# A change to a kernel

A Trainium2 kernel in Tile. Each change is traced through the code before it is run; then its result is given, and at the end why.

## The inputs

From the reference program:

~~~python
D_MODEL = 2048
BATCH = 1
SEQ = 256
DEPTH = 1
CHUNK = 64
GLA_HEADS = 4
GLA_V = D_MODEL // 2
GLA_DV = GLA_V // GLA_HEADS
GLA_DK = GLA_DV // 2
GLA_QK = GLA_HEADS * GLA_DK
GLA_LOWRANK = 16
GLA_TAU = 16.0
CONV_WIDTH = D_MODEL // 2
CONV_K = 3
D_FF = 11 * D_MODEL // 4
EPS = 1e-6
SPLITS = (GLA_QK, GLA_QK, GLA_V, GLA_V, GLA_LOWRANK,
          CONV_WIDTH, CONV_WIDTH, CONV_WIDTH, D_MODEL, D_MODEL)
N_IN = sum(SPLITS)
kernel_name = "hybrid_gla_shortconv_convffn_adaln"
_drawn_inputs = setup_inputs
def setup_inputs(seed: int = 0) -> dict:
    key = jax.random.key(seed)
    ks = jax.random.split(key, 16)
    nrm = lambda k, shape, scale: jax.random.normal(k, shape, jnp.float32) * scale
    return {
        "x": nrm(ks[0], (BATCH, SEQ, D_MODEL), 1.0),
        "c": nrm(ks[1], (BATCH, D_MODEL), 1.0),
        "w_ada": nrm(ks[2], (DEPTH, D_MODEL, 6 * D_MODEL), 0.5 * D_MODEL ** -0.5),
        "b_ada": nrm(ks[3], (DEPTH, 6 * D_MODEL), 0.01),
        "norm_g": 1.0 + nrm(ks[4], (DEPTH, 4, D_MODEL), 0.05),
        "w_in": nrm(ks[5], (DEPTH, D_MODEL, N_IN), D_MODEL ** -0.5),
        "w_a2": nrm(ks[6], (DEPTH, GLA_LOWRANK, GLA_QK), GLA_LOWRANK ** -0.5),
        "b_a2": nrm(ks[7], (DEPTH, GLA_QK), 0.1),
        "gla_norm_g": 1.0 + nrm(ks[8], (DEPTH, GLA_DV), 0.05),
        "w_out_gla": nrm(ks[9], (DEPTH, GLA_V, D_MODEL), GLA_V ** -0.5),
        "conv_mix_w": nrm(ks[10], (DEPTH, CONV_K, CONV_WIDTH), 0.5),
        "w_out_conv": nrm(ks[11], (DEPTH, CONV_WIDTH, D_MODEL), CONV_WIDTH ** -0.5),
        "w_o": nrm(ks[12], (DEPTH, D_MODEL, D_MODEL), D_MODEL ** -0.5),
        "w_up": nrm(ks[13], (DEPTH, D_MODEL, 2 * D_FF), D_MODEL ** -0.5),
        "ffn_conv_w": nrm(ks[14], (DEPTH, CONV_K, D_FF), 0.5),
        "w_down": nrm(ks[15], (DEPTH, D_FF, D_MODEL), D_FF ** -0.5),
    }
def setup_inputs(seed=0):
    import zlib
    import numpy as np
    out = dict(_drawn_inputs(seed))
    spreads = {}
    factors = {'b_ada': 3.39, 'b_a2': 7.13, 'gla_norm_g': 7.474}
    for name, (base, spread) in spreads.items():
        noise = np.random.default_rng([zlib.crc32(name.encode()), seed]).standard_normal(out[name].shape)
        drawn = base * np.exp(spread * noise) if base else spread * noise
        out[name] = __import__('jax').numpy.asarray(drawn.astype(out[name].dtype))
    for name, factor in factors.items():
        out[name] = (out[name] * factor).astype(out[name].dtype)
    return out
~~~

## The kernel

This version passes the check below.

~~~python
from contextlib import ExitStack
import concourse.bass as bass
import concourse.tile as tile
from concourse import mybir
from concourse.masks import make_identity, make_lower_triangular
from concourse._compat import with_exitstack
F32 = mybir.dt.float32
F32R = mybir.dt.float32r
AF = mybir.ActivationFunctionType
ALU = mybir.AluOpType
AX = mybir.AxisListType
PSUM = bass.MemoryType.PSUM
P = 128
T = 256
D = 2048
KD = D // P
H = 4
DK = 128
DV = 256
LR = 16
CW = 1024
FF = 5632
NFF = FF // P
EPS = 1e-6
TAU = 16.0
KT = 2
NC = 512
C_Q, C_K, C_V, C_R, C_LR = 0, 512, 1024, 2048, 3072
C_CB, C_CC, C_CX = 3088, 4112, 5136
C_GA, C_GB = 6160, 8208
RAW_BUFS, SPLIT_BUFS = 6, 3
LOOK_SPLIT, LOOK_DMA = 3, 7
T1 = 4
LAG = 4
HOLD = 3
KEEP = 1
SLICES = [(0, 4), (4, 8), (8, 12), (12, 16)]
BURST, SPARE, AFTER, DELAY = 0, 3, 1, 2
ON_PE = {(0, k) for k in (9, 11, 13)}
@with_exitstack
def hybrid_layer(ctx, tc, x, c, w_ada, b_ada, norm_g, w_in, w_a2, b_a2, gla_norm_g,
                 w_out_gla, conv_mix_w, w_out_conv, w_o, w_up, ffn_conv_w, w_down, out):
    nc = tc.nc
    pool = ctx.enter_context(tc.tile_pool(name="sb", bufs=1))
    psum = ctx.enter_context(tc.tile_pool(name="ps", bufs=1, space=PSUM))
    count = [0]
    def sb(shape, tag, bufs=1, dt=F32):
        count[0] += 1
        return pool.tile(list(shape), dt, tag=tag, bufs=bufs, name=f"{tag}_{count[0]}")
    def mm_banks():
        count[0] += 1
        return psum.tile([P, 2, 512], F32, tag="mm", bufs=3, name=f"mm_{count[0]}")
    def sm_bank():
        count[0] += 1
        return psum.tile([P, 512], F32, tag="sm", bufs=2, name=f"sm_{count[0]}")
    def t2(cols=512):
        return sb([P, cols], "t2", 4)
    def t1(cols=T):
        return sb([P, cols], "t1", T1)
    def f(ap):
        return ap.bitcast(F32)
    ident = sb([P, P], "ident")
    make_identity(nc, ident)
    ones = sb([P, P], "ones")
    nc.vector.memset(ones, 1.0)
    eps = sb([P, 1], "eps")
    nc.vector.memset(eps, EPS)
    tri = sb([P, P], "tri")
    make_lower_triangular(nc, tri, 1.0, diag=False)
    nc.gpsimd.memset(tri[64:128, 0:64], 0.0)
    sel = sb([P, 32], "sel")
    nc.vector.reduce_sum(sel, ident.rearrange("p (q m) -> p m q", q=4), axis=AX.X)
    sel2 = sb([P, 2, 32], "sel2")
    nc.gpsimd.memset(sel2, 0.0)
    for i in range(2):
        nc.vector.tensor_copy(sel2[64 * i:64 * i + 64, i, :], sel[64 * i:64 * i + 64, :])
    x_tok = sb([P, 2, D], "XF")
    v_c = t2(P)
    nc.sync.dma_start(v_c[0:16, :], c.rearrange("b (r p) -> (b r) p", p=P))
    for s in range(2):
        nc.sync.dma_start(x_tok[:, s, :], x[0, s * P:(s + 1) * P, :])
    v_1 = t2(P)
    nc.scalar.dma_start(v_1[0:96, :], b_ada.rearrange("l (r p) -> (l r) p", p=P))
    v_2 = t2(P)
    nc.scalar.dma_start(v_2[0:64, :], norm_g.rearrange("l n (r p) -> (l n r) p", p=P))
    nc.scalar.dma_start(v_2[64:88, :], conv_mix_w.rearrange("l k (r p) -> (l k r) p", p=P))
    nc.scalar.dma_start(v_2[88:90, :], gla_norm_g.rearrange("l (r p) -> (l r) p", p=P))
    def to_cols(src, rows, tag):
        ps = sm_bank()
        nc.tensor.transpose(ps[:, 0:rows], src, ident[0:rows, 0:rows])
        t = sb([P, rows], tag)
        nc.vector.tensor_copy(t, ps[:, 0:rows])
        return t
    c_col = to_cols(v_c[0:16, :], 16, "ccol")
    sil = sb([P, KD], "sil")
    nc.scalar.activation(sil, c_col, AF.Sigmoid)
    nc.vector.tensor_mul(sil, sil, c_col)
    b_col = to_cols(v_1[0:96, :], 96, "bcol")
    p_col = to_cols(v_2[0:90, :], 90, "pcol")
    ng = lambda i: p_col[:, 16 * i:16 * (i + 1)]
    cw = lambda k, j: p_col[:, 64 + 8 * k + j:64 + 8 * k + j + 1]
    gln = lambda i: p_col[:, 88 + i:89 + i]
    f_col = sb([P, 132], "fcol")
    w_lr_raw = sb([P, KD, LR], "lrraw")
    w_a2b = sb([2 * LR + 1, 512], "wa2")
    fw = lambda k, j: f_col[:, NFF * k + j:NFF * k + j + 1]
    def rstd(src, n):
        r = sb([P, 2], "rs2", 2)
        nc.scalar.activation(r, src, AF.Sqrt, scale=1.0 / n, bias=eps)
        nc.vector.reciprocal(r, r)
        ps = sm_bank()
        for s in range(2):
            dg = t1(P)
            nc.vector.tensor_scalar_mul(dg, ident, r[:, s:s + 1])
            nc.tensor.matmul(ps[:, s * P:(s + 1) * P], ones, dg, start=True, stop=True)
        return ps[:, 0:T]
    def warm(func):
        nc.scalar.activation(sb([P, 1], "warm", 2), eps, func)
    def over(row, n):
        return row.rearrange("p (o t) -> p o t", o=1).to_broadcast([P, n, T])
    ssq = sb([P, 2], "ssq")
    for s in range(2):
        junk = sb([P, D], "g8", 5)
        nc.scalar.activation(junk, x_tok[:, s, :], AF.Square, accum_out=ssq[:, s:s + 1])
    r0 = sb([P, 2], "r0")
    xn = sb([P, KD, T], "B")
    for s in range(2):
        r = r0[:, s:s + 1]
        nc.scalar.activation(r, ssq[:, s:s + 1], AF.Sqrt, scale=1.0 / D, bias=eps)
        nc.vector.reciprocal(r, r)
        xt = sb([P, D], "g8", 5)
        nc.vector.tensor_scalar_mul(xt, x_tok[:, s, :], r)
        for q in range(4):
            ps = sm_bank()
            for a in range(4):
                nc.tensor.transpose(ps[:, a * P:(a + 1) * P], xt[:, (4 * q + a) * P:(4 * q + a + 1) * P], ident)
            nc.scalar.copy(xn[:, 4 * q:4 * q + 4, s * P:(s + 1) * P], ps.rearrange("p (a t) -> p a t", a=4))
    h_hi = sb([P, KD, T + 2], "H1", 1, F32R)
    h_lo = sb([P, KD, T], "H2", 1, F32R)
    mod1 = sb([P, 2, KD], "mod1")
    bmod1 = sb([P, 2, KD], "bmod1")
    nc.vector.tensor_copy(bmod1[:, 0, :], b_col[:, 0:16])
    nc.vector.tensor_scalar_add(bmod1[:, 1, :], b_col[:, 16:32], 1.0)
    acc_s, cols_s = {}, {}
    folded = []
    def fold(acc):
        n = acc.shape[-1]
        tr = sb([P, CW], "raw", RAW_BUFS)[:, 0:n]
        nc.vector.transpose(tr, acc)
        part = sb([P, 32], "fold", 4)[:, 0:n // 32]
        folded.append(nc.vector.reduce_sum(part, tr.rearrange("p (b j) -> p b j", j=32), axis=AX.X).ins)
        return part.rearrange("p (c r) -> p r c", r=4)
    def fold_cols(ps, part, first, last):
        for r in range(4):
            nc.tensor.matmul(ps[32 * r:32 * r + 32, 0:part.shape[-1]], sel, part[:, r, :],
                             start=first, stop=last, skip_group_check=True)
    def sum_cols(s, lhs, rhs):
        a, b = SLICES[s]
        n = b - a
        first = s not in cols_s
        if first:
            cols_s[s] = sm_bank()
        for j in range(2):
            for q in range(n):
                nc.tensor.matmul(cols_s[s][:, n * j + q:n * j + q + 1], lhs[:, j, q * P:(q + 1) * P], rhs,
                                 start=first and j == 0 and q == 0, stop=False, skip_group_check=True)
    def make_h(s):
        with tc.high_priority():
            make_h_(s)
    def make_h_(s):
        a, b = SLICES[s]
        n = b - a
        first = s not in cols_s
        ps = sm_bank() if first else cols_s.pop(s)
        fold_cols(ps, acc_s.pop(s), first, True)
        m = mod1[:, :, a:b]
        nc.vector.tensor_add(m, ps[:, 0:2 * n].rearrange("p (j q) -> p j q", j=2), bmod1[:, :, a:b])
        nc.vector.tensor_mul(m[:, 1, :], m[:, 1, :], ng(0)[:, a:b])
        for k in range(a, b):
            scale, bias = mod1[:, 1, k:k + 1], mod1[:, 0, k:k + 1]
            h = t1()
            if s == 0:
                nc.scalar.activation(h_hi[:, k, 0:T], xn[:, k, :], AF.Identity, scale=scale, bias=bias)
                nc.vector.tensor_scalar(h, xn[:, k, :], scale, bias, op0=ALU.mult, op1=ALU.add)
            else:
                nc.scalar.activation(h, xn[:, k, :], AF.Identity, scale=scale, bias=bias)
                nc.scalar.copy(h_hi[:, k, 0:T], h)
            sub = nc.vector.tensor_sub(h_lo[:, k, :], h, f(h_hi[:, k, 0:T]))
            if k == 1:
                folded.append(sub.ins)
    class Chunk:
        def __init__(self, group, k0):
            self.g, self.k0 = group, k0
        def dma(self):
            g = self.g
            self.raw = sb([P, KT, NC], "raw", RAW_BUFS)
            r = g.row0 + self.k0 * P
            nc.sync.dma_start(
                self.raw, g.w[r:r + KT * P, g.n0:g.n0 + NC].rearrange("(t p) n -> p t n", p=P))
        def split(self):
            self.hi = sb([P, KT, NC], "whi", SPLIT_BUFS, F32R)
            nc.scalar.copy(self.hi, self.raw)
            self.lo = sb([P, KT, NC], "wlo", SPLIT_BUFS, F32R)
            nc.vector.tensor_sub(self.lo, self.raw, f(self.hi))
        def mm(self):
            self.g.mm(self)
    class Feat:
        def __init__(self, w, n0, kts, hi, lo, post, row0=0, pair=True, cols=T, segs=None, per=4, apart=False):
            self.w, self.n0, self.kts, self.hi, self.lo = w, n0, kts, hi, lo
            self.post, self.row0, self.pair, self.cols = post, row0, pair, cols
            self.segs, self.per, self.apart = segs or [(0, kts)], per, apart
        def chunks(self):
            return [Chunk(self, k) for k in range(0, self.kts, KT)]
        def mm(self, ch):
            seg = [i for i, (a, b) in enumerate(self.segs) if a <= ch.k0 < b][0]
            first, last = ch.k0 == self.segs[seg][0], ch.k0 + KT == self.segs[seg][1]
            if first:
                self.ps = [mm_banks() for _ in range(1 if self.pair and not self.apart else 2)]
            for j in range(4):
                if self.apart:
                    dst = self.ps[j // 2][:, 0, (j % 2) * T:(j % 2 + 1) * T]
                elif self.pair:
                    dst = self.ps[0][:, j // 2, (j % 2) * T:(j % 2 + 1) * T]
                else:
                    dst = self.ps[j // 2][:, j % 2, 0:self.cols]
                first_in_bank = first and (j % 2 == 0 or not self.pair)
                for t in range(KT):
                    k = ch.k0 + t
                    n = slice(j * P, (j + 1) * P)
                    end = last and t == KT - 1
                    for i, (w, m, cols) in enumerate((
                        (ch.hi, self.hi, self.cols), (ch.hi, self.lo, T), (ch.lo, self.hi, self.cols))):
                        nc.tensor.matmul(
                            dst[:, 0:cols], w[:, t, n], m(k, cols),
                            start=first_in_bank and t == 0 and i == 0, stop=end and i == 2,
                            skip_group_check=True)
                if last and (not self.pair or self.apart) and j % 2:
                    ps = self.ps[j // 2]
                    self.post(j - 1, tiles(ps[:, 0, :]) if self.apart else ps)
            if last and self.pair and not self.apart:
                v = self.ps[0].rearrange("p b (a t) -> p (b a) t", a=2)
                for j in range(0, 4, self.per):
                    if len(self.segs) > 1:
                        self.post(j, v[:, j:j + self.per, :], seg)
                    else:
                        self.post(j, v[:, j:j + self.per, :])
    class Tok:
        def __init__(self, w, n0, kts, hi, lo, post, row0=0, segs=None, tail=False):
            self.w, self.n0, self.kts, self.hi, self.lo = w, n0, kts, hi, lo
            self.post, self.row0, self.tail = post, row0, tail
            self.segs = segs or [(0, kts)]
            self.held = []
        def chunks(self):
            return [Chunk(self, k) for k in range(0, self.kts, KT)]
        def mm(self, ch):
            seg = [i for i, (a, b) in enumerate(self.segs) if a <= ch.k0 < b][0]
            first, last = ch.k0 == self.segs[seg][0], ch.k0 + KT == self.segs[seg][1]
            if first:
                self.ps = mm_banks()
                self.out = [mm_banks()[:, 0, :] if self.tail and s else self.ps[:, s, :] for s in range(2)]
            self.held.append((ch, first, last))
            if self.tail and self.kts - HOLD * KT <= ch.k0 and not last:
                return
            for s in range(2):
                for c, first, last in self.held:
                    for t in range(KT):
                        k = c.k0 + t
                        for i, (m, w) in enumerate(((self.hi, c.hi), (self.hi, c.lo), (self.lo, c.hi))):
                            nc.tensor.matmul(
                                self.out[s], m(k, T)[:, s * P:(s + 1) * P], w[:, t, :],
                                start=first and t == 0 and i == 0,
                                stop=last and t == KT - 1 and i == 2)
                if last and self.tail:
                    self.post(s, self.out[s])
            self.held = []
            if last and not self.tail:
                if len(self.segs) > 1:
                    self.post(self.ps, seg)
                else:
                    self.post(self.ps)
    class Gemv:
        def __init__(self, mod, half, k, done):
            self.c0, self.k, self.done = mod * D + half * CW, k, done
            self.state = None
        def dma(self):
            self.raw = sb([P, CW], "raw", RAW_BUFS)
            nc.sync.dma_start(self.raw, w_ada[0, self.k * P:(self.k + 1) * P, self.c0:self.c0 + CW])
        def split(self):
            if self.k == 0:
                gemv_acc[self.c0] = sb([P, CW], "acc", 1)
                nc.vector.tensor_scalar_mul(gemv_acc[self.c0], self.raw, sil[:, 0:1])
            else:
                a = gemv_acc[self.c0]
                nc.vector.scalar_tensor_tensor(
                    a, self.raw, sil[:, self.k:self.k + 1], a, op0=ALU.mult, op1=ALU.add)
            if self.k == KD - 1:
                self.done(gemv_acc.pop(self.c0))
        def mm(self):
            pass
    class Ada:
        def __init__(self, s, k):
            self.s, self.k = s, k
            a, b = SLICES[s]
            self.c0, self.n = a * P, (b - a) * P
        def dma(self):
            self.raw = sb([P, 2, self.n], "raw", RAW_BUFS)
            for j in range(2):
                nc.sync.dma_start(self.raw[:, j, :], w_ada[0, self.k * P:(self.k + 1) * P,
                                                           j * D + self.c0:j * D + self.c0 + self.n])
        def split(self):
            s, k = self.s, self.k
            if (s, k) not in ON_PE:
                sc = sil[:, k:k + 1]
                if s not in acc_s:
                    acc_s[s] = sb([P, 2, self.n], "c4", 2)
                    nc.vector.tensor_scalar_mul(acc_s[s], self.raw, sc)
                else:
                    a = acc_s[s]
                    nc.vector.scalar_tensor_tensor(a, self.raw, sc, a, op0=ALU.mult, op1=ALU.add)
            if k == KD - 1:
                with tc.high_priority():
                    acc_s[s] = fold(acc_s[s].rearrange("p j n -> p (j n)"))
        def mm(self):
            s = self.s
            if (s, self.k) in ON_PE:
                sum_cols(s, self.raw, sil[:, self.k:self.k + 1])
            if self.k == KD - 1:
                hooks.setdefault(pos[2] + (DELAY if s else 0), []).append(lambda: make_h(s))
    def run_all(g):
        for _ in g:
            pass
    gemv_acc = {}
    stream = []
    hooks = {}
    pos = [0, 0, 0]
    def pump(n_mm, look_dma=LOOK_DMA, each=None):
        for _ in range(n_mm):
            i = pos[2]
            ch = stream[i]
            while pos[0] < min(len(stream), i + 1 + look_dma) and pos[0] < pos[1] + RAW_BUFS:
                stream[pos[0]].dma()
                pos[0] += 1
            while pos[1] < min(len(stream), i + 1 + LOOK_SPLIT, KD + 1 if i < KD else len(stream)):
                if pos[1] >= pos[0]:
                    stream[pos[0]].dma()
                    pos[0] += 1
                if KD <= pos[1] < KD + AFTER:
                    with tc.issue_after(folded[min(pos[1] - KD, 1)]):
                        stream[pos[1]].split()
                else:
                    stream[pos[1]].split()
                pos[1] += 1
            stream[i].mm()
            for g in hooks.pop(i, ()):
                g()
            pos[2] += 1
            if each and isinstance(ch, Chunk):
                each()
    hh = lambda k, n: h_hi[:, k, 0:n]
    hl = lambda k, n: h_lo[:, k, 0:n]
    win = w_in[0]
    cc_t = {}
    yb = {}
    def post_cc(g):
        def post(j, v):
            cc_t[g] = sb([P, 2, 4, T], "g8", 5)
            nc.scalar.copy(cc_t[g][:, 0], v)
        return post
    def conv(dst, pt, w):
        for a in range(2):
            nc.scalar.mul(dst[:, a, :], pt[:, a, 0:T], w(0, a))
            for i in (1, 2):
                nc.vector.scalar_tensor_tensor(dst[:, a, :], pt[:, a, i:T + i], w(i, a), dst[:, a, :],
                                               op0=ALU.mult, op1=ALU.add)
    def padded():
        pt = sb([P, 2, T + 2], "pt", 2)
        nc.gpsimd.memset(pt[:, :, 0:2], 0.0)
        return pt
    def post_cx(g):
        def post(j, v):
            pt = padded()
            nc.vector.tensor_mul(pt[:, :, 2:], v, cc_t[g][:, 0, j:j + 2, :])
            conv(cc_t[g][:, 1, j:j + 2, :], pt, lambda i, a: cw(i, 4 * g + j + a))
        return post
    def split_pair(hi, lo, src):
        copy = nc.scalar.copy(hi, src)
        nc.vector.tensor_sub(lo, src, f(hi))
        return copy.ins
    def tiles(t, n=2):
        return t.rearrange("p (a t) -> p a t", a=n)
    def post_cb(g):
        def post(j, v):
            if not yb:
                yb["t"] = sb([P, 2, 8, T], "B", 1, F32R)
            t = tiles(t2())
            nc.vector.tensor_mul(t, v, cc_t[g][:, 1, j:j + 2, :])
            k = 4 * g + j
            split_pair(yb["t"][:, 0, k:k + 2, :], yb["t"][:, 1, k:k + 2, :], t)
        return post
    gb_t, ga_t = {}, {}
    def gather(d, ps, seg, scale=None):
        if seg == 0:
            if scale is None:
                nc.scalar.copy(d, ps)
            else:
                nc.scalar.mul(d, ps, scale)
        elif scale is None:
            nc.vector.tensor_add(d, ps, d)
        else:
            nc.vector.scalar_tensor_tensor(d, ps, scale, d, op0=ALU.mult, op1=ALU.add)
    def post_gb(g):
        def post(j, v, seg=0):
            if not gb_t:
                gb_t["t"] = sb([P, KD, T], "A")
            gather(gb_t["t"][:, 4 * g + j:4 * g + j + 4, :], v, seg)
        return post
    def post_yb(g):
        def post(j, v):
            u = gb_t["t"][:, 4 * g + j:4 * g + j + 4, :]
            nc.vector.tensor_mul(u, v, u)
        return post
    qk, vt, sr, og = {}, {}, {}, {}
    def post_q(j, v, seg):
        if not qk:
            qk["t"] = sb([P, 2, 1024], "g8", 5)
        gather(tiles(qk["t"][:, 0], 4), v, seg, DK ** -0.5)
    def post_k(ps, seg):
        gather(qk["t"][:, 1].rearrange("p (s n) -> p s n", s=2), ps, seg)
    def post_v(g):
        def post(ps, seg):
            if not vt:
                vt["t"] = sb([P, 2, CW], "g8", 5)
            gather(vt["t"][:, :, g * 512:(g + 1) * 512], ps, seg)
        return post
    def post_r(g):
        def post(j, v, seg):
            if not sr:
                sr["t"] = sb([P, 8, T], "g8", 5)
            gather(sr["t"][:, 4 * g + j:4 * g + j + 4, :], v, seg)
        return post
    def gates():
        for g in range(4):
            d = gb_t["t"][:, 4 * g:4 * g + 4, :]
            nc.scalar.activation(d, d, AF.Sigmoid)
            yield
        for j in range(4):
            d = sr["t"][:, 2 * j:2 * j + 2, :]
            t = t2()
            tv = t.rearrange("p (a t) -> p a t", a=2)
            nc.scalar.activation(tv, d, AF.Sigmoid)
            nc.vector.tensor_mul(d, d, tv)
            yield
    def post_ga(g):
        def post(j, v):
            if not ga_t:
                ga_t["t"] = sb([P, KD, T], "B")
            nc.scalar.copy(ga_t["t"][:, 4 * g + j:4 * g + j + 4, :], v)
        return post
    dtot = sb([P, 16], "dtot")
    def gla_gates():
        yield from gates()
        w2 = sb([P, KD, 2 * LR], "t2", 4, F32R)
        nc.scalar.copy(w2[:, :, 0:LR], w_lr_raw)
        nc.vector.tensor_sub(w2[:, :, LR:], w_lr_raw, f(w2[:, :, 0:LR]))
        yield
        ps = sm_bank()
        for k in range(KD):
            nc.tensor.matmul(ps[0:2 * LR, 0:T], w2[:, k, :], hh(k, T), start=k == 0, stop=False, skip_group_check=True)
            nc.tensor.matmul(ps[0:LR, 0:T], w2[:, k, 0:LR], hl(k, T), start=False, stop=k == KD - 1,
                             skip_group_check=True)
            if k % 4 == 3:
                yield
        lrT = sb([2 * LR + 1, T], "t1", T1)
        nc.vector.memset(lrT[2 * LR:, :], 1.0)
        nc.vector.tensor_copy(lrT[0:2 * LR, :], ps[0:2 * LR, 0:T])
        yield
        ls = sb([P, 2, 512], "c4", 2)
        for s in range(2):
            z = sm_bank()
            nc.tensor.matmul(z, lrT[:, s * P:(s + 1) * P], w_a2b, start=True, stop=True)
            a = t2()
            nc.scalar.activation(a, z, AF.Abs)
            nc.scalar.activation(a, a, AF.Exp, scale=-1.0)
            nc.scalar.activation(a, a, AF.Ln, bias=1.0)
            nc.vector.scalar_tensor_tensor(ls[:, s, :], z, 0.0, a, op0=ALU.min, op1=ALU.subtract)
            yield
        yield
        kd = qk["t"][:, 1].rearrange("p (s d) -> p s d", s=2)
        for s in range(2):
            sx = sm_bank()
            nc.tensor.matmul(sx, tri, ls[:, s, :], start=True, stop=True)
            dec = t2()
            nc.scalar.activation(dec, sx, AF.Exp, scale=1.0 / TAU)
            nc.vector.tensor_mul(kd[:, s, :], kd[:, s, :], dec)
            yield
        parts_ = [fold(ls[:, s, :]) for s in range(2)]
        yield
        yield
        yield
        ps = sm_bank()
        for s in range(2):
            for i in range(2):
                c4 = 2 * s + i
                for r in range(4):
                    nc.tensor.matmul(ps[32 * r:32 * r + 32, 4 * c4:4 * c4 + 4], sel2[:, i, :], parts_[s][:, r, :],
                                     start=True, stop=True, skip_group_check=True)
        nc.scalar.activation(dtot, ps[:, 0:16], AF.Exp, scale=1.0 / TAU)
    def gla_heads():
        kd = qk["t"][:, 1].rearrange("p (s d) -> p s d", s=2)
        og["hi"] = sb([P, 8, T], "g8", 5, F32R)
        og["lo"] = sb([P, 8, T], "g8", 5, F32R)
        v = vt["t"]
        for h in range(H):
            S = sb([P, 4, DV], "c4", 2)
            kv = [sm_bank(), sm_bank()]
            for c4 in range(4):
                s, half = c4 // 2, c4 % 2
                rows = slice(64 * half, 64 * half + 64)
                nc.tensor.matmul(kv[half][:, s * DV:(s + 1) * DV], kd[rows, s, h * DK:(h + 1) * DK],
                                 v[rows, s, h * DV:(h + 1) * DV], start=True, stop=True)
            yield
            nc.scalar.copy(S[:, 0, :], kv[0][:, 0:DV])
            for c4 in range(1, 4):
                nc.vector.scalar_tensor_tensor(
                    S[:, c4, :], S[:, c4 - 1, :], dtot[:, 4 * c4 + h:4 * c4 + h + 1],
                    kv[c4 % 2][:, (c4 // 2) * DV:(c4 // 2 + 1) * DV], op0=ALU.mult, op1=ALU.add)
            yield
            yield
            po = sm_bank()
            qT = qk["t"][:, 0].rearrange("p (h t) -> p h t", h=4)[:, h, :]
            for dv in range(2):
                for c4 in range(4):
                    nc.tensor.matmul(po[:, dv * T + c4 * 64:dv * T + (c4 + 1) * 64],
                                     S[:, c4, dv * P:(dv + 1) * P], qT[:, c4 * 64:(c4 + 1) * 64],
                                     start=True, stop=True)
            sq = t2()
            nc.scalar.activation(sq, po, AF.Square)
            yield
            sum2 = t1()
            nc.vector.tensor_add(sum2, sq[:, 0:T], sq[:, T:2 * T])
            yield
            pm = sm_bank()
            nc.tensor.matmul(pm[:, 0:T], ones, sum2, start=True, stop=True)
            yield
            rs = t1()
            nc.scalar.activation(rs, pm[:, 0:T], AF.Sqrt, scale=1.0 / DV, bias=eps)
            nc.vector.reciprocal(rs, rs)
            yield
            o = t2()
            ov = o.rearrange("p (a t) -> p a t", a=2)
            nc.vector.tensor_mul(ov, po.rearrange("p (a t) -> p a t", a=2), over(rs, 2))
            for dv in range(2):
                nc.vector.scalar_tensor_tensor(ov[:, dv, :], ov[:, dv, :], gln(dv), sr["t"][:, 2 * h + dv, :],
                                               op0=ALU.mult, op1=ALU.mult)
            og["last"] = split_pair(og["hi"][:, 2 * h:2 * h + 2, :], og["lo"][:, 2 * h:2 * h + 2, :], ov)
            yield
    m_t, y_t = {}, {}
    gg1 = sb([P, KD], "gg1")
    def post_ya(g):
        def post(j, v):
            if not m_t:
                m_t["hi"] = sb([P, KD, T + 2], "H1", 1, F32R)
                m_t["lo"] = sb([P, KD, T], "H2", 1, F32R)
            k = 4 * g + j
            t = tiles(t2())
            nc.vector.tensor_mul(t, v, ga_t["t"][:, k:k + 2, :])
            nc.vector.tensor_add(t, t, gb_t["t"][:, k:k + 2, :])
            split_pair(m_t["hi"][:, k:k + 2, 0:T], m_t["lo"][:, k:k + 2, :], t)
        return post
    ys = sb([P, 2, 4], "ys")
    r1 = sb([P, 2], "r1")
    rows = {}
    def to_rows(name, cols, tag, bufs, after):
        ps = sm_bank()
        nc.tensor.transpose(ps[0:KD, 0:P], cols, ident)
        by = t1(P)
        nc.vector.tensor_copy(by[0:KD, :], ps[0:KD, 0:P])
        yield
        rows[name] = sb([P, D], tag, bufs)
        for q in range(4):
            ps = sm_bank()
            for j in range(4):
                nc.tensor.matmul(ps[:, j * P:(j + 1) * P], ident[0:KD, 4 * q + j:4 * q + j + 1].to_broadcast([KD, P]),
                                 by[0:KD, :], start=True, stop=True)
            with tc.issue_after(after):
                nc.scalar.copy(rows[name][:, 512 * q:512 * (q + 1)], ps)
            yield
    def post_y(i):
        n = slice(512 * i, 512 * (i + 1))
        def squares(s, ps):
            nc.scalar.activation(t2(), ps, AF.Square, accum_out=ys[:, s, i:i + 1])
        def post(ps):
            if not y_t:
                y_t["t"] = sb([P, 2, D], "A")
            for s in range(2):
                squares(s, ps[:, s, :])
            g = rows["g1"][:, n].rearrange("p (o n) -> p o n", o=1).to_broadcast([P, 2, 512])
            nc.vector.tensor_mul(y_t["t"][:, :, n], ps, g)
        def post_last(s, ps):
            with tc.high_priority():
                squares(s, ps)
                nc.vector.tensor_mul(y_t["t"][:, s, n], ps, rows["g1"][:, n])
                r = r1[:, s:s + 1]
                nc.vector.reduce_sum(r, ys[:, s, :], axis=AX.X)
                nc.scalar.activation(r, r, AF.Sqrt, scale=1.0 / D, bias=eps)
                nc.vector.reciprocal(r, r)
        return post_last if i == 3 else post
    s2 = sb([P, KD], "s2")
    sh2 = sb([P, KD], "sh2")
    def cols_of(dst, add, mul, mod, half):
        def done(acc):
            part = fold(acc)
            hooks.setdefault(pos[1] + LAG, []).append(lambda: cols(part))
        def cols(part):
            ps = sm_bank()
            fold_cols(ps, part, True, True)
            ks = slice(8 * half, 8 * half + 8)
            b = b_col[:, 16 * mod + 8 * half:16 * mod + 8 * half + 8]
            if add:
                nc.vector.scalar_tensor_tensor(dst[:, ks], ps[:, 0:8], add, b, op0=ALU.add, op1=ALU.add)
            else:
                nc.vector.tensor_add(dst[:, ks], ps[:, 0:8], b)
            if mul is not None:
                nc.vector.tensor_mul(dst[:, ks], dst[:, ks], mul[:, ks])
        return done
    gg2 = sb([P, KD], "gg2")
    gemvs = []
    for mod, dst, add, mul in ((2, gg1, None, ng(1)), (4, s2, 1.0, ng(2)), (3, sh2, None, None)):
        for half in range(2):
            d = cols_of(dst, add, mul, mod, half)
            gemvs += [Gemv(mod, half, k, d) for k in range(KD)]
    gemvs2 = []
    for half in range(2):
        d = cols_of(gg2, None, ng(3), 5, half)
        gemvs2 += [Gemv(5, half, k, d) for k in range(KD)]
    def merge(chunks, extra, every):
        got, n = [], 0.0
        for ch in chunks:
            got.append(ch)
            n += 1.0 / every
            while n >= 1.0 and extra:
                got.append(extra.pop(0))
                n -= 1.0
        return got
    early = [Feat(win, C_GB + 512 * i, KD, hh, hl, post_gb(i), segs=SLICES if i >= KEEP else None) for i in range(4)]
    early += [Feat(win, C_Q, KD, hh, hl, post_q, segs=SLICES), Tok(win, C_K, KD, hh, hl, post_k, segs=SLICES)]
    early += [Tok(win, C_V + 512 * i, KD, hh, hl, post_v(i), segs=SLICES) for i in range(2)]
    early += [Feat(win, C_R + 512 * i, KD, hh, hl, post_r(i), segs=SLICES) for i in range(2)]
    ech = [g.chunks() for g in early]
    stream += [Ada(0, k) for k in range(KD)]
    for s, (a, b) in enumerate(SLICES):
        part = [ch for g in ech for ch in g if a <= ch.k0 < b]
        nxt = [Ada(s + 1, k) for k in range(KD)] if s + 1 < len(SLICES) else []
        stream += part[:2] + nxt[:BURST]
        nxt = nxt[BURST:]
        stream += merge(part[2:], nxt, (len(part) - 2 - SPARE) / (KD - BURST))
        assert not nxt
    n_early = len(stream)
    late = []
    for g in (Feat(win, C_CC, KD, hh, hl, post_cc(0)), Feat(win, C_CX, KD, hh, hl, post_cx(0), per=2),
              Feat(win, C_CB, KD, hh, hl, post_cb(0), per=2),
              Feat(win, C_CC + 512, KD, hh, hl, post_cc(1)), Feat(win, C_CX + 512, KD, hh, hl, post_cx(1), per=2),
              Feat(win, C_CB + 512, KD, hh, hl, post_cb(1), per=2)):
        late += g.chunks()
    pre_to = late[-1]
    ybh = lambda k, n: yb["t"][:, 0, k, 0:n]
    ybl = lambda k, n: yb["t"][:, 1, k, 0:n]
    for i in range(4):
        late += Feat(w_out_conv[0], 512 * i, 8, ybh, ybl, post_yb(i)).chunks()
    gla_at = late[-1]
    for i in range(4):
        late += Feat(win, C_GA + 512 * i, KD, hh, hl, post_ga(i)).chunks()
    gla_to = late[-1]
    ogh = lambda k, n: og["hi"][:, k, 0:n]
    ogl = lambda k, n: og["lo"][:, k, 0:n]
    for i in range(4):
        late += Feat(w_out_gla[0], 512 * i, 8, ogh, ogl, post_ya(i), per=2).chunks()
    mh = lambda k, n: m_t["hi"][:, k, 0:n]
    ml = lambda k, n: m_t["lo"][:, k, 0:n]
    for i in range(4):
        late += Tok(w_o[0], 512 * i, KD, mh, ml, post_y(i), tail=i == 3).chunks()
    late = merge(late, gemvs, (len(late) - 8) / len(gemvs))
    assert not gemvs
    stream += late
    n_mixer = len(stream)
    xs = {}
    xh = lambda k, n: xs["hi"][:, k, 0:n]
    xl = lambda k, n: xs["lo"][:, k, 0:n]
    r2 = {}
    act = {}
    gl = {}
    def normed(ps):
        b = sb([P, 2], "bias", 4)
        nc.vector.reduce_sum(b, ps[:, :, T:T + 2], axis=AX.X)
        t = tiles(t2())
        nc.vector.tensor_mul(t, ps[:, :, 0:T], over(r2["t"], 2))
        return t, b
    def post_gate(g):
        def post(j, ps):
            if j == 0:
                gl[g] = sb([P, 4, T], "c4", 2)
            t, b = normed(ps)
            pt = padded()
            for a in range(2):
                nc.scalar.activation(pt[:, a, 2:], t[:, a, :], AF.Identity, bias=b[:, a:a + 1])
            cv = tiles(t2())
            conv(cv, pt, lambda i, a: fw(i, 4 * g + j + a))
            nc.scalar.activation(gl[g][:, j:j + 2, :], cv, AF.Gelu_apprx_tanh)
        return post
    def post_up(g):
        def post(j, ps):
            if j == 0:
                act[g] = sb([P, 2, 4, T], "g8", 5, F32R)
            t, b = normed(ps)
            for a in range(2):
                nc.vector.scalar_tensor_tensor(t[:, a, :], t[:, a, :], b[:, a:a + 1], gl[g][:, j + a, :],
                                               op0=ALU.add, op1=ALU.mult)
            split_pair(act[g][:, 0, j:j + 2, :], act[g][:, 1, j:j + 2, :], t)
        return post
    yp = {}
    zs = sb([P, 8], "zs")
    def post_down(part, i):
        n = slice(512 * i, 512 * (i + 1))
        def sums(s):
            d = yp["t"][:, s, n]
            j = t2()
            nc.scalar.activation(j, d, AF.Square, accum_out=zs[:, 4 * s + i:4 * s + i + 1])
            nc.vector.tensor_mul(d, d, rows["g2"][:, n])
        def post(ps):
            if not yp:
                yp["t"] = sb([P, 2, D], "A")
            d = yp["t"][:, :, n]
            if part == 0:
                nc.scalar.copy(d, ps)
            else:
                nc.vector.tensor_add(d, ps, d)
            if part == 2:
                for s in range(2):
                    sums(s)
        def post_last(s, ps):
            d = yp["t"][:, s, n]
            nc.vector.tensor_add(d, ps, d)
            sums(s)
            finish(s)
        return post_last if part == 2 and i == 3 else post
    z = sb([P, 2], "zr")
    def finish(s):
        nc.vector.reduce_sum(z[:, s:s + 1], zs[:, 4 * s:4 * s + 4], axis=AX.X)
        nc.scalar.activation(z[:, s:s + 1], z[:, s:s + 1], AF.Sqrt, scale=1.0 / D, bias=eps)
        nc.vector.reciprocal(z[:, s:s + 1], z[:, s:s + 1])
        o = sb([P, D], "g8", 5)
        for i in range(4):
            n = slice(512 * i, 512 * (i + 1))
            nc.vector.scalar_tensor_tensor(o[:, n], yp["t"][:, s, n], z[:, s:s + 1], x_tok[:, s, n],
                                           op0=ALU.mult, op1=ALU.add)
            (nc.sync if i % 2 else nc.scalar).dma_start(out[0, s * P:(s + 1) * P, n], o[:, n])
    ffn = []
    parts = ((0, 4), (4, 8), (8, 11))
    for part, (a, b) in enumerate(parts):
        for g in range(a, b):
            ffn += Feat(w_up[0], 512 * g, KD, xh, xl, post_gate(g), pair=False, cols=T + 2).chunks()
            ffn += Feat(w_up[0], FF + 512 * g, KD, xh, xl, post_up(g), pair=False, cols=T + 2).chunks()
        ah = lambda k, n, a=a: act[a + k // 4][:, 0, k % 4, 0:n]
        al = lambda k, n, a=a: act[a + k // 4][:, 1, k % 4, 0:n]
        for i in range(4):
            ffn += Tok(w_down[0], 512 * i, 4 * (b - a), ah, al, post_down(part, i), row0=a * 512,
                       tail=part == 2 and i == 3).chunks()
    g2_at = gemvs2[-1]
    stream += ffn[:16] + merge(ffn[16:], gemvs2, 6)
    assert not gemvs2
    bg = None
    def later_loads():
        v_3 = t2(2 * P)
        nc.sync.dma_start(
            v_3[0:66, :].rearrange("r (a p) -> r a p", p=P),
            ffn_conv_w.rearrange("l k (r p) -> (l k r) p", p=P).rearrange("(a r) p -> r a p", r=66),
        )
        nc.sync.dma_start(w_lr_raw, w_in[0, :, C_LR:C_LR + LR].rearrange("(t p) n -> p t n", p=P))
        for i in range(2):
            nc.sync.dma_start(w_a2b[i * LR:(i + 1) * LR, :], w_a2[0])
        nc.sync.dma_start(w_a2b[2 * LR:, :], b_a2)
        for a in range(2):
            ps = sm_bank()
            nc.tensor.transpose(ps[:, 0:66], v_3[0:66, a * P:(a + 1) * P], ident[0:66, 0:66])
            nc.vector.tensor_copy(f_col[:, 66 * a:66 * (a + 1)], ps[:, 0:66])
    def step_bg():
        if bg is not None:
            next(bg, None)
    pump(n_early - 16)
    later_loads()
    pump(16)
    bg = gla_gates()
    pump(stream.index(pre_to) + 1 - pos[2], each=step_bg)
    run_all(bg)
    bg = None
    pump(stream.index(gla_at) + 1 - pos[2])
    bg = gla_heads()
    pump(stream.index(gla_to) + 1 - pos[2], each=step_bg)
    run_all(bg)
    nc.scalar.activation(ga_t["t"], ga_t["t"], AF.Sigmoid)
    bg = None
    bg = to_rows("g1", gg1, "g8", 5, og["last"])
    pump(6, each=step_bg)
    run_all(bg)
    bg = None
    pump(n_mixer - 4 - pos[2])
    warm(AF.Sqrt)
    pump(4)
    ssq2 = sb([P, 2, 4], "ssq2")
    with tc.high_priority():
        xs["hi"] = sb([P, KD, T + 2], "H1", 1, F32R)
        xs["lo"] = sb([P, KD, T], "H2", 1, F32R)
        nc.vector.tensor_copy(xs["hi"][:, :, T], sh2)
        nc.vector.tensor_sub(xs["hi"][:, :, T + 1], sh2, f(xs["hi"][:, :, T]))
        for q in range(4):
            n = slice(512 * q, 512 * (q + 1))
            for s in range(2):
                nc.vector.scalar_tensor_tensor(x_tok[:, s, n], y_t["t"][:, s, n], r1[:, s:s + 1], x_tok[:, s, n],
                                               op0=ALU.mult, op1=ALU.add)
            for k in range(4 * q, 4 * q + 4, 2):
                ps = sm_bank()
                for a in range(2):
                    for s in range(2):
                        nc.tensor.transpose(ps[:, a * T + s * P:a * T + (s + 1) * P],
                                            x_tok[:, s, (k + a) * P:(k + a + 1) * P], ident)
                for a in range(2):
                    sc, x1 = s2[:, k + a:k + a + 1], ps[:, a * T:(a + 1) * T]
                    hi = xs["hi"][:, k + a, 0:T]
                    nc.scalar.mul(hi, x1, sc)
                    nc.vector.scalar_tensor_tensor(xs["lo"][:, k + a, :], x1, sc, f(hi),
                                                   op0=ALU.mult, op1=ALU.subtract)
    def norm2():
        for q in range(4):
            for s in range(2):
                nc.scalar.activation(t2(), x_tok[:, s, 512 * q:512 * (q + 1)], AF.Square,
                                     accum_out=ssq2[:, s, q:q + 1])
            yield
        ssqr = sb([P, 2], "ssqr")
        nc.vector.reduce_sum(ssqr, ssq2, axis=AX.X)
        yield
        with tc.high_priority():
            r2["t"] = sb([P, T], "rms", 1)
            nc.scalar.copy(r2["t"], rstd(ssqr, D))
    bg = norm2()
    pump(1)
    pump(6, each=step_bg)
    run_all(bg)
    bg = None
    pump(stream.index(g2_at) + 4 - pos[2])
    bg = to_rows("g2", gg2, "B", 1, og["last"])
    pump(6, each=step_bg)
    run_all(bg)
    bg = None
    pump(len(stream) - pos[2])
_INS = ["x", "c", "w_ada", "b_ada", "norm_g", "w_in", "w_a2", "b_a2", "gla_norm_g", "w_out_gla",
        "conv_mix_w", "w_out_conv", "w_o", "w_up", "ffn_conv_w", "w_down"]
def kernel(**inputs):
    import numpy as _np
    import concourse.bacc as _bacc
    from concourse.bass_utils import run_bass_kernel_spmd as _run
    nc = _bacc.Bacc("TRN2", target_bir_lowering=False, num_devices=1)
    arrays, args = {}, []
    for name in _INS:
        a = _np.ascontiguousarray(inputs[name])
        arrays[f"in_{name}_dram"] = a
        args.append(nc.dram_tensor(f"in_{name}_dram", a.shape, mybir.dt.from_np(a.dtype), kind="ExternalInput").ap())
    args.append(nc.dram_tensor("out_dram", (1, T, D), F32, kind="ExternalOutput").ap())
    with tile.TileContext(nc) as tc:
        hybrid_layer(tc, *args)
    r = _run(nc, [arrays], core_ids=[0])
    return r.results[0]["out_dram"]
~~~

## The check

Each version is built for the chip and then run in the instruction-level simulator with its race detector on. The run must end, and the outputs must be finite and agree with the reference within bounds. A version can fail by a data race, a semaphore race, a deadlock, NaN or inf, wrong values, a read of memory that it has not written, or a refusal by the build. The simulator fills memory that was never written with NaN and refuses most reads of bytes that still belong to an earlier tile. Tile gives a tile its slot at its first write; tiles of one tag take their slots in the order in which the code first writes them, while other ready work may be reordered; a deadlock over slots is found when the kernel is built.

## Change 1, to the kernel above

~~~diff
--- before.py
+++ after.py
@@ -362,9 +362,10 @@
     cc_t = {}
     yb = {}
     def post_cc(g):
-        def post(j, v):
-            cc_t[g] = sb([P, 2, 4, T], "g8", 5)
-            nc.scalar.copy(cc_t[g][:, 0], v)
+        def post(j, v, seg):
+            if seg == 0:
+                cc_t[g] = sb([P, 2, 4, T], "g8", 5)
+            gather(cc_t[g][:, 0], v, seg)
         return post
     def conv(dst, pt, w):
         for a in range(2):
@@ -433,22 +434,22 @@
             gather(vt["t"][:, :, g * 512:(g + 1) * 512], ps, seg)
         return post
     def post_r(g):
-        def post(j, v, seg):
+        def post(j, v):
             if not sr:
                 sr["t"] = sb([P, 8, T], "g8", 5)
-            gather(sr["t"][:, 4 * g + j:4 * g + j + 4, :], v, seg)
-        return post
-    def gates():
+            nc.scalar.copy(sr["t"][:, 4 * g + j:4 * g + j + 4, :], v)
+        return post
+    def sigmoids(t):
         for g in range(4):
-            d = gb_t["t"][:, 4 * g:4 * g + 4, :]
+            d = t[:, 4 * g:4 * g + 4, :]
             nc.scalar.activation(d, d, AF.Sigmoid)
             yield
+    def silus(t):
         for j in range(4):
-            d = sr["t"][:, 2 * j:2 * j + 2, :]
-            t = t2()
-            tv = t.rearrange("p (a t) -> p a t", a=2)
-            nc.scalar.activation(tv, d, AF.Sigmoid)
-            nc.vector.tensor_mul(d, d, tv)
+            d = t[:, 2 * j:2 * j + 2, :]
+            g = tiles(t2())
+            nc.scalar.activation(g, d, AF.Sigmoid)
+            nc.vector.tensor_mul(d, d, g)
             yield
     def post_ga(g):
         def post(j, v):
@@ -458,7 +459,7 @@
         return post
     dtot = sb([P, 16], "dtot")
     def gla_gates():
-        yield from gates()
+        yield from sigmoids(gb_t["t"])
         w2 = sb([P, KD, 2 * LR], "t2", 4, F32R)
         nc.scalar.copy(w2[:, :, 0:LR], w_lr_raw)
         nc.vector.tensor_sub(w2[:, :, LR:], w_lr_raw, f(w2[:, :, 0:LR]))
@@ -475,15 +476,20 @@
         nc.vector.tensor_copy(lrT[0:2 * LR, :], ps[0:2 * LR, 0:T])
         yield
         ls = sb([P, 2, 512], "c4", 2)
+        z, e = [], []
         for s in range(2):
-            z = sm_bank()
-            nc.tensor.matmul(z, lrT[:, s * P:(s + 1) * P], w_a2b, start=True, stop=True)
-            a = t2()
-            nc.scalar.activation(a, z, AF.Abs)
-            nc.scalar.activation(a, a, AF.Exp, scale=-1.0)
-            nc.scalar.activation(a, a, AF.Ln, bias=1.0)
-            nc.vector.scalar_tensor_tensor(ls[:, s, :], z, 0.0, a, op0=ALU.min, op1=ALU.subtract)
-            yield
+            z.append(sm_bank())
+            nc.tensor.matmul(z[s], lrT[:, s * P:(s + 1) * P], w_a2b, start=True, stop=True)
+            yield
+        for s in range(2):
+            e.append(t2())
+            nc.scalar.activation(e[s], z[s], AF.Abs)
+            nc.scalar.activation(e[s], e[s], AF.Exp, scale=-1.0)
+        yield
+        for s in range(2):
+            nc.scalar.activation(e[s], e[s], AF.Ln, bias=1.0)
+            nc.vector.scalar_tensor_tensor(ls[:, s, :], z[s], 0.0, e[s], op0=ALU.min, op1=ALU.subtract)
+        yield
         yield
         kd = qk["t"][:, 1].rearrange("p (s d) -> p s d", s=2)
         for s in range(2):
@@ -506,6 +512,7 @@
                                      start=True, stop=True, skip_group_check=True)
         nc.scalar.activation(dtot, ps[:, 0:16], AF.Exp, scale=1.0 / TAU)
     def gla_heads():
+        yield from silus(sr["t"])
         kd = qk["t"][:, 1].rearrange("p (s d) -> p s d", s=2)
         og["hi"] = sb([P, 8, T], "g8", 5, F32R)
         og["lo"] = sb([P, 8, T], "g8", 5, F32R)
@@ -645,7 +652,7 @@
     early = [Feat(win, C_GB + 512 * i, KD, hh, hl, post_gb(i), segs=SLICES if i >= KEEP else None) for i in range(4)]
     early += [Feat(win, C_Q, KD, hh, hl, post_q, segs=SLICES), Tok(win, C_K, KD, hh, hl, post_k, segs=SLICES)]
     early += [Tok(win, C_V + 512 * i, KD, hh, hl, post_v(i), segs=SLICES) for i in range(2)]
-    early += [Feat(win, C_R + 512 * i, KD, hh, hl, post_r(i), segs=SLICES) for i in range(2)]
+    early += [Feat(win, C_CC + 512 * i, KD, hh, hl, post_cc(i), segs=SLICES) for i in range(2)]
     ech = [g.chunks() for g in early]
     stream += [Ada(0, k) for k in range(KD)]
     for s, (a, b) in enumerate(SLICES):
@@ -657,17 +664,15 @@
         assert not nxt
     n_early = len(stream)
     late = []
-    for g in (Feat(win, C_CC, KD, hh, hl, post_cc(0)), Feat(win, C_CX, KD, hh, hl, post_cx(0), per=2),
-              Feat(win, C_CB, KD, hh, hl, post_cb(0), per=2),
-              Feat(win, C_CC + 512, KD, hh, hl, post_cc(1)), Feat(win, C_CX + 512, KD, hh, hl, post_cx(1), per=2),
-              Feat(win, C_CB + 512, KD, hh, hl, post_cb(1), per=2)):
+    for g in (Feat(win, C_CX, KD, hh, hl, post_cx(0), per=2), Feat(win, C_CB, KD, hh, hl, post_cb(0), per=2),
+              Feat(win, C_CX + 512, KD, hh, hl, post_cx(1), per=2), Feat(win, C_CB + 512, KD, hh, hl, post_cb(1), per=2),
+              Feat(win, C_R, KD, hh, hl, post_r(0)), Feat(win, C_R + 512, KD, hh, hl, post_r(1))):
         late += g.chunks()
-    pre_to = late[-1]
+    gla_at = late[-1]
     ybh = lambda k, n: yb["t"][:, 0, k, 0:n]
     ybl = lambda k, n: yb["t"][:, 1, k, 0:n]
     for i in range(4):
         late += Feat(w_out_conv[0], 512 * i, 8, ybh, ybl, post_yb(i)).chunks()
-    gla_at = late[-1]
     for i in range(4):
         late += Feat(win, C_GA + 512 * i, KD, hh, hl, post_ga(i)).chunks()
     gla_to = late[-1]
@@ -790,15 +795,14 @@
     later_loads()
     pump(16)
     bg = gla_gates()
-    pump(stream.index(pre_to) + 1 - pos[2], each=step_bg)
+    pump(stream.index(gla_at) + 1 - pos[2], each=step_bg)
     run_all(bg)
-    bg = None
-    pump(stream.index(gla_at) + 1 - pos[2])
-    bg = gla_heads()
+    def gla_then_gates():
+        yield from gla_heads()
+        yield from sigmoids(ga_t["t"])
+    bg = gla_then_gates()
     pump(stream.index(gla_to) + 1 - pos[2], each=step_bg)
     run_all(bg)
-    nc.scalar.activation(ga_t["t"], ga_t["t"], AF.Sigmoid)
-    bg = None
     bg = to_rows("g1", gg1, "g8", 5, og["last"])
     pump(6, each=step_bg)
     run_all(bg)
~~~

### Trace

1. The diff in order.
- `post_cc`: takes `seg`, allocates `cc_t[g]` (tag "g8", [128,2,4,256], 8 KiB per partition) at segment 0, and gathers into its half 0.
- `post_r`: loses `seg`; a ScalarE copy goes from PSUM to `sr["t"]` (tag "g8").
- `gates` is split into `sigmoids(t)` (four in-place steps, one yield each) and `silus(t)` (four steps, one t2 tile each).
- `gla_gates`: calls `sigmoids(gb_t["t"])`; both `z` banks (tag "sm", 2 slots) and both `e` tiles (tag "t2", 4 slots) are now live together.
- `gla_heads`: begins with `silus(sr["t"])`.
- `early`: the C_CC pair replaces the C_R pair. `late`: C_CX, C_CB, C_CX, C_CB, C_R, C_R. `gla_at` is now the last C_R chunk; `pre_to` is gone.
- Driver: `gla_gates` runs up to `gla_at`; `gla_then_gates` chains the heads and `sigmoids(ga_t["t"])` up to `gla_to`. The single whole-tile sigmoid after `run_all(bg)` is removed.

2. `post_cc` and segments. The `Feat` has four segments, `pair` true and `per=4`, so `self.post(j, v[:, j:j + self.per, :], seg)` runs with j=0 and seg 0..3. Segment 0 copies with `nc.scalar.copy(d, ps)`; segments 1..3 run `nc.vector.tensor_add(d, ps, d)`, with one PSUM input and one SBUF input, both [128,4,256]. That suits VectorE, which may take one tensor input from PSUM. `cc_t[g][:, 0]` is complete when the early stream ends, and `post_cx(g)` in `late` reads it afterwards.

3. `post_r` has no segments in `late`, so the call is `self.post(j, v)`, which matches the new signature. `sr["t"]` has 8 blocks: g=0 writes 0:4 and g=1 writes 4:8. Both are written by the end of chunk `gla_at`. `silus` runs at the first `next` after that, so its reads have writers.

4. Do the "g8" slots run out? First writes after the four norm tiles come in the order qk, vt, cc0, cc1, sr, which makes five tiles for five slots. `og["hi"]` and `og["lo"]` need two more. They are first written at the end of head 0, after `post_cb(0)` and `post_cb(1)` have taken the last reads of cc0 and cc1; those posts do not depend on og. The next tile, `rows["g1"]`, follows the last reads of qk, vt and sr. No cycle of slots appears.

5. Can the two live `z` banks deadlock against `cols`, which also calls `sm_bank()`? If a hook fires between the z matmuls and the Ln step, its `fold_cols` needs a third slot. z[0] and z[1] are released by the Abs and the `scalar_tensor_tensor`, which need only t2, c4 and z itself, and nothing produced by `cols`. The two e tiles leave two t2 slots for `post_cb`, whose tile is freed after its own `split_pair`. The hook merely waits. `ls` (tag "c4") is first written after the early accumulators were folded, so it has a slot.

6. Stream counts. C_CC and C_R each have two features of 8 chunks, so `early` keeps its length and `assert not nxt` sees the same numbers. `late` also keeps six features of 8 chunks before the `w_out_conv` ones, so the gemv merge ratio is unchanged. `post_yb` multiplies `gb_t` only after `gla_at`, and `run_all(bg)` has finished `sigmoids(gb_t["t"])` by then.

7. The chained generator needs its steps counted. `each` is called once per `Chunk` (Gemv entries are skipped), after `stream[i].mm()`. From `gla_at` exclusive to `gla_to` inclusive there are four `w_out_conv` features of 8/2 = 4 chunks (16), then four C_GA features of 16/2 = 8 chunks (32), 48 in all. `post_ga(g)` runs inside the mm of the last chunk of feature g: chunk 24 for g=0, 32 for g=1, 40 for g=2, 48 for g=3.

8. Steps of the generator. `silus` yields 4 times: steps 1 to 4. Each head yields after the kv matmuls, after the S chain, once bare, after `sq`, after `sum2`, after `pm`, after `rs`, and at its end: 8 yields. Four heads take steps 5 to 36. Step 37 exhausts `gla_heads` and evaluates `sigmoids(ga_t["t"])`; `ga_t` has existed since chunk 24.
- Step 37 handles blocks 0:4, written at chunk 24.
- Step 38 handles blocks 4:8, written at chunk 32.
- Step 39 handles blocks 8:12. Their only writer, `post_ga(2)`, comes at chunk 40.
- Step 40 handles blocks 12:16. Their writer, `post_ga(3)`, comes at chunk 48.

9. Does anything delay steps 39 and 40? `step_bg` calls `next(bg, None)` unconditionally after each of the 48 chunks, and `sigmoids` holds no test of progress. The order is fixed when the code is traced: `nc.scalar.activation(d, d, AF.Sigmoid)` on blocks 8:12 is recorded before the copy that fills them. Tile's tracking therefore sees a write after a read and keeps that order; it cannot turn it into a read of the later copy.

10. What is in those bytes? `ga_t["t"]` has tag "B" with one slot, 16 × 256 × 4 = 16 KiB per partition. It receives the slot at `post_ga(0)`. The previous owner was `yb["t"]`, [P,2,8,T], also 16 KiB. Blocks 8:16 of `ga_t` fall on the `yb` lo half, written by `post_cb`. At steps 39 and 40 they still belong to that earlier tile, and `ga_t` has written only blocks 0:8. The simulator refuses such a read.

11. Were it not refused, `post_ga(2)` and `post_ga(3)` would later overwrite blocks 8:16 with raw gate values, and `post_ya` would multiply by gates that never passed the sigmoid. The removed whole-tile sigmoid stood after `run_all(bg)`, hence after chunk 48, and nothing replaces that position. Wrong values would be the second symptom.

12. Remaining places: `to_rows` takes `og["last"]`, set by head 3 at step 36, before its use. The moved Exp and Ln passes keep their order within each `e[s]`.

13. Weighing: slots, banks and signatures hold up. The early sigmoid on blocks 8:12 of `ga_t` is certain on every schedule because the recorded order is fixed, and it is met before any output comparison. The forecast is a refused read of bytes still belonging to the `yb` tile, with wrong gate values hidden behind it.

Verdict before the run: it reads memory that it has not written, or goes out of bounds (chance of passing: 3 in 100).

### Result

The version read memory that it had not written, or went out of bounds.

~~~text
RuntimeError: Attempt to read data for sbuf tensor B_785_5409 (id: 706) accessed memory that's potentially conflicting with
  - B_512_3391 (line 49, id: 458)
~~~

## Trying a fix

Steps 8 to 10 found this fault. Tensor B_785 in the message is `ga_t["t"]`, the reader; B_512 is likely `yb["t"]`, the earlier owner of tag "B". A repair must hold each quarter's sigmoid until its `post_ga` has been recorded, while keeping the four-part chain.

~~~diff
--- before.py
+++ after.py
@@ -457,4 +457,5 @@
                 ga_t["t"] = sb([P, KD, T], "B")
             nc.scalar.copy(ga_t["t"][:, 4 * g + j:4 * g + j + 4, :], v)
+            ga_t[g] = True
         return post
     dtot = sb([P, 16], "dtot")
@@ -800,5 +801,10 @@
     def gla_then_gates():
         yield from gla_heads()
-        yield from sigmoids(ga_t["t"])
+        quarters = sigmoids(ga_t["t"])
+        for g in range(4):
+            while g not in ga_t:
+                yield
+            next(quarters)
+            yield
     bg = gla_then_gates()
     pump(stream.index(gla_to) + 1 - pos[2], each=step_bg)
~~~

The marks 0 to 3 appear at chunks 24, 32, 40 and 48, so the quarters are recorded at steps 37, 38, 40 and 48, each after its own copy and before `post_ya`. The new wait could loop forever in `run_all` if a mark were missing, but all four exist by chunk 48. The integer keys leave `ga_t["t"]` alone. The remaining risk is a hidden fault in the reordered slots or in the two live `z` banks, which the trace found sound. Chance of passing: 90 in 100.

The patched version passed the check.

The run confirms that a build with each quarter's sigmoid held until its copy is recorded passes the simulator's check; the patched version was not run on a chip. The patch cures the fault and keeps the chain. It gives up the fixed pace: quarter 8:12 moves from step 39 to 40, and 12:16 from step 40 to 48, after the last C_GA chunk. Running `sigmoids(ga_t["t"])` after `run_all(bg)` would also mend it.

## Why change 1 failed

Deciding rule, from the check's terms: most reads of bytes still belonging to an earlier tile are refused, this one among them. In the passing kernel the whole-tile sigmoid stood after `run_all(bg)`, behind all four copies.

A chip would be harmed (not run): by the recorded order the copies later overwrite 8:16 with raw gates, and `post_ya` multiplies by them without a sigmoid.

The trace in hindsight. Steps 7 and 8 decided it; their counts hold. Step 10 is false in "At steps 39 and 40 they still belong to that earlier tile, and `ga_t` has written only blocks 0:8": that holds at step 39, but at step 40 `post_ga(2)`, run at chunk 40, has already written 8:12, so only 12:16 is unwritten. The raw gates of step 11 cannot arise in the patched version, where each sigmoid is recorded after its copy. The result bears out step 9: the read was not moved behind the later copy.

To carry over. When a whole-tile operation placed after a loop becomes a background generator stepped inside that loop, count its steps against the chunk at which each slice is written, and look for a test that holds the generator back.
